# A change to a kernel

A Trainium2 kernel in raw Bass. Each change is traced through the code before it is run; then its result is given, and at the end why.

## The inputs

From the reference program:

~~~python
D_MODEL = 1024
BATCH = 1
SEQ = 2048
DEPTH = 1
DEC_BATCH = 1
DEC_SEQ = 32
PAST_LEN = 128
CHUNK = 64
EPS = 1e-6
LRU_W = D_MODEL // 2
LRU_HEADS = 8
LRU_HD = LRU_W // LRU_HEADS
CONV_W = 4
LRU_C = 8.0
SSM_W = D_MODEL - LRU_W
SSM_H = 16
SSM_G = SSM_W // SSM_H
SSM_P = 64
MIX_W = LRU_W + SSM_W
IN_W = 2 * LRU_W + SSM_W
D_FF = -(-8 * D_MODEL // (3 * 256)) * 256
kernel_name = "hymba_rglru_s5_streaming_step"
~~~

The reference program's inputs, by name, type and shape:

~~~text
x_prompt: float32 [1, 2048, 1024]
x_sample: float32 [1, 32, 1024]
state_conv: float32 [1, 1, 3, 512]
state_lru: float32 [1, 1, 512]
state_ssm_re: float32 [1, 1, 32, 64]
state_ssm_im: float32 [1, 1, 32, 64]
norm_mix: float32 [1, 1024]
w_in: float32 [1, 1024, 1536]
conv_w: float32 [1, 4, 512]
conv_b: float32 [1, 512]
lru_wa: float32 [1, 8, 64, 64]
lru_ba: float32 [1, 512]
lru_wx: float32 [1, 8, 64, 64]
lru_bx: float32 [1, 512]
lru_lambda: float32 [1, 512]
ssm_lambda_re: float32 [1, 32, 64]
ssm_lambda_im: float32 [1, 32, 64]
ssm_b_re: float32 [1, 32, 64, 16]
ssm_b_im: float32 [1, 32, 64, 16]
ssm_c_re: float32 [1, 32, 16, 64]
ssm_c_im: float32 [1, 32, 16, 64]
ssm_d: float32 [1, 512]
ssm_log_dt: float32 [1, 32]
ssm_w_glu: float32 [1, 512, 512]
ssm_b_glu: float32 [1, 512]
norm_lru_out: float32 [1, 512]
norm_ssm_out: float32 [1, 512]
w_out: float32 [1, 1024, 1024]
norm_ffn: float32 [1, 1024]
w_gate: float32 [1, 1024, 2816]
w_up: float32 [1, 1024, 2816]
w_down: float32 [1, 2816, 1024]
norm_final: float32 [1024]
~~~

## The kernel

This version passes the check below. Parts that the changes do not touch are left out, as marked.

~~~python
import math
from contextlib import ExitStack
import concourse.bass as bass
from concourse import mybir
F32 = mybir.dt.float32
F32R = mybir.dt.float32r
ALU = mybir.AluOpType
ACT = mybir.ActivationFunctionType
P = 128
D = 1024
SEQ, DEC_SEQ = 2048, 32
BLOCKS = 1
# ... lines 13 to 15 left out
NB, T = 5, 416
LAST = NB - 1
TPL = SEQ - LAST * T
L = 8
C5, CPL = T // L, TPL // L
W5 = C5 + 2
# ... lines 22 to 24 left out
KL = LRU_W // P
G, HG, NP_ = 32, 16, 64
GP = G // 2
GE = P // HG
D_FF = 2816
NF = D_FF // P
NPAIR = NF // 2
CONV_W = 4
# ... lines 33 to 36 left out
MAGIC = 1.5 * 2.0 ** 23
MAGIC12 = 1.5 * 2.0 ** 11
TWO_PI = 2.0 * math.pi
# ... lines 40 to 43 left out
RING, LEAD_HI, LEAD_LO = 6, 3, 2
assert TPL + TS == T and TPL % L == 0
IN_ORDER = [("us", 0), ("us", 1), ("us", 2), ("us", 3), ("xl", 0), ("xl", 1), ("gl", 0), ("gl", 1),
            ("gl", 2), ("gl", 3), ("xl", 2), ("xl", 3)]
MIXER = [(16, ("sq1", 0)), (16, ("sq1", 1)), (17, ("sq1", 2)), (17, ("sq1", 3)), (21, ("n1", 0)),
# ... lines 49 to 51 left out
         (30, ("la", 0)), (30, ("gl", 3)), (30, ("s5", 0)), (31, ("lb", 0)), (32, ("lc", 0)), (33, ("ld", 0)), (33, ("s5", 1)),
         (34, ("ld", 1)), (34, ("s5", 2)), (34, ("xl", 2)), (35, ("xl", 3)), (35, ("s5", 3)), (36, ("ga", 2)), (36, ("s5", 4)),
# ... lines 54 to 60 stand in the diff
         (64, ("h2", 2)), (64, ("h2", 3))]
# ... lines 62 to 78 stand in the diff
    out = [(kind, 0, j) for kind, j in FIRST] + [("x", 1, 0)]
    for b in range(NB):
# ... lines 81 to 85 left out
        for place, step in enumerate(order):
# ... lines 87 to 106 left out
PREP = {}
for _k, _b, _j in STEPS:
    if _k in ("ck", "bt"):
        PREP[(_k, _j, 0)] = len(PREP)
# ... lines 111 to 117 stand in the diff
        USE[(_k, _b, _j, 1)] = len(USE)
    elif _k == "s5":
# ... lines 120 to 128 left out
def build(nc, a, outs):
    with ExitStack() as ctx:
        def sem(name):
            return ctx.enter_context(nc.semaphore(name))
        def at(name, shape, dt, offset):
            return nc.alloc_sbuf_tensor_at(name, shape, dt, offset=offset)
        top = [(nc.sbuf_base + 31) // 32 * 32]
        def take(nbytes):
            top[0] += (nbytes + 31) // 32 * 32
            return top[0] - (nbytes + 31) // 32 * 32
        def sb(name, shape, dt=F32):
# ... lines 140 to 151 stand in the diff
        w_hl = [at(f"w_hl{i}", [P, 2, U], F32R, R0 + i * 8 * U) for i in range(RING)]
        w_raw = [at(f"w_raw{i}", [P, U], F32, R0 + i * 8 * U + 4 * U) for i in range(RING)]
# ... lines 154 to 156 left out
        xl = sb("xl", [P, T + 2 * (CONV_W - 1)])
        rstd = sb("rstd", [P, T])
        u5 = sb("u5", [P, G, C5])
        x_acc, act_hl = [], []
        for i in range(2):
            if i:
                PR = top[0]
            x_acc.append(sb(f"x_acc{i}", [P, KD, T]))
# ... lines 165 to 183 stand in the diff
        btT = [at(f"btT{i}", [P, GE, P], F32, PT + i * GE * P * 4) for i in range(2)]
        assert PT + 2 * GE * P * 4 <= top[0]
        pz = sb("pz", [P, 20, G])
        p5 = sb("p5", [P, 3, G])
        kf = sb("kf", [P, NPOW])
        jrow = sb("jrow", [P, W5])
        lmask = sb("lmask", [P, W5])
        tau = sb("tau", [P, 3, G])
        rho = sb("rho", [P, G])
        dsk = sb("dsk", [HG, G])
# ... lines 194 to 212 stand in the diff
        SGN, NS2PI, HPI, CL, NCL, N2CL = 0, 1, 2, 4, 8, 12
        def v1(c):
            return vec[:, c:c + 1]
        def sm(c):
            return small[:, c:c + 1]
        par_a, par_b, par_c, consts = sem("par_a"), sem("par_b"), sem("par_c"), sem("consts")
        dt_done, ang_done, pow_done, pl_done = sem("dt_done"), sem("ang_done"), sem("pow_done"), sem("pl_done")
# ... lines 220 to 227 stand in the diff
        m_full, m_free = sem("m_full"), [sem(f"m_free{i}") for i in range(3)]
        gate_full, up_full, dn_full = sem("gate_full"), sem("up_full"), sem("dn_full")
        gate_free, up_free, dn_free = sem("gate_free"), sem("up_free"), sem("dn_free")
        ff_hi, ff_lo = sem("ff_hi"), sem("ff_lo")
        v_step, a_step = sem("v_step"), sem("a_step")
        sq_done, sum_done, rec_done, rstd_done = sem("sq_done"), sem("sum_done"), sem("rec_done"), sem("rstd_done")
        h_made, h_hi, h_lo = sem("h_made"), sem("h_hi"), sem("h_lo")
        conv_done, bx_done, gates_done, q_done = sem("conv_done"), sem("bx_done"), sem("gates_done"), sem("q_done")
# ... lines 236 to 242 stand in the diff
        block = ctx.enter_context(nc.Block())
        def wait_m(eng, key):
            eng.wait_ge(m_full, USE[key] + 1)
            return SH + USE[key] % 3
        def m_freed(key):
            return m_free[USE[key] % 3]
        def wait_evacuated(eng, key):
            eng.wait_ge(m_free[USE[key] % 3], USE[key] // 3 + 1)
# ... lines 251 to 267 left out
        def _(sp):
# ... lines 269 to 272 left out
            def load_unit(u):
# ... lines 274 to 280 left out
                elif kind == "gate":
                    src = a["w_ffn"][j][:, 0:D]
                elif kind == "up":
                    src = a["w_ffn"][j][:, D:2 * D]
                elif kind == "dn":
                    src = a["w_ffn"][(2 * b + j) % NF][:, 2 * D:3 * D]
                else:
                    src = a["w_in"][IN_ORDER.index((kind, j))]
                sp.dma_start(dst, src).then_inc(w_in[u % RING], 16)
            load_x(0)
            for dst, name in ((bc[:], "bc"), (ident[:], "ident"), (dsk[:], "dsk")):
                sp.dma_start(dst, a[name]).then_inc(par_b, 16)
            sp.dma_start(jrow[:], a["jrow"][:, 0:W5]).then_inc(par_b, 16)
# ... lines 294 to 300 stand in the diff
                load_unit(u)
            def load_v(gt):
                t = gt % GP
                sp.dma_start(s5v[gt % 3][:], v_dram[:, 2 * t:2 * t + 2, :]).then_inc(v_in[gt % 3], 16)
# ... lines 305 to 307 left out
            def load_t(gt):
                t, dst = gt % GP, s5t[gt % 4]
# ... lines 310 to 321 left out
            for step in STEPS:
# ... lines 323 to 331 left out
                elif kind == "kt":
                    sp.wait_ge(zero_st, 16 * KL)
# ... lines 334 to 340 stand in the diff
                    sp.wait_ge(g_st, 16 * KL * b) if b else None
                    for s in range(L):
                        sp.dma_start(u5[s * HG:(s + 1) * HG, :, :],
# ... lines 344 to 354 stand in the diff
                        for gt in range(3):
# ... lines 356 to 386 left out
                if step in UNIT:
# ... lines 388 to 398 left out
                    elif kind == "glu":
                        sp.wait_ge(m_full, USE[(*step, 1)] + 1)
                    else:
                        sp.wait_ge(m_full, USE[step] + 1)
# ... lines 403 to 409 stand in the diff
            sp.wait_ge(ylru_done, NB * KL)
# ... lines 411 to 415 left out
        def _(po):
# ... lines 417 to 423 left out
            def sum_up(which, b, m):
                n = SUM_AT[(which, b)]
                po.wait_ge(sq_done, SQ_AT[(which, b)] + m + 1)
                if m == 1:
                    i = NORM_N[(which, b)]
                    if i:
                        k, o = NORMS[i - 1]
                        po.wait_ge(m_full, USE[(k, o, 0)] + 1)
                    if which == "nl":
                        po.wait_ge(ylru_done, KL * (b + 1))
                else:
# ... lines 435 to 440 stand in the diff
                    for m in (2 * j, 2 * j + 1):
# ... lines 442 to 451 left out
                elif kind == "s5" and j < GP:
                    gt, t, s = b * GP + j, j, j % 2
                    tab = s5t[gt % 4]
                    po.wait_ge(w_done, gt + 1)
# ... lines 456 to 494 stand in the diff
            def link(ins):
                links[0] += 1
                ins.then_inc(a_step, 1)
                act.wait_ge(a_step, links[0])
# ... lines 499 to 517 left out
            for step in STEPS:
# ... lines 519 to 523 left out
                if kind == "pa":
                    act.wait_ge(par_a, 64)
                    act.wait_ge(consts, 4)
                    act.activation(pz[:, 0, :], p5[:, 2, :], ACT.Exp).then_inc(dt_done, 1)
                    link(act.activation(pz[:, 16, 0:KL], vec[:, LAM:LAM + KL], ACT.Abs))
# ... lines 529 to 541 stand in the diff
                    for half in range(2):
                        act.wait_ge(bt_prod, 2 * j + half + 1)
# ... lines 544 to 554 stand in the diff
                    if (kind, j) == ("nfs", 0):
# ... lines 556 to 661 left out
        def _(pe):
# ... lines 663 to 666 left out
            def m_bank(key):
                n = USE[key]
                if n >= 3:
                    pe.wait_ge(m_free[n % 3], n // 3)
                return SH + n % 3
# ... lines 672 to 680 left out
            def product(out, u, c0, x, kn, ready=None):
                slot = w_hl[u % RING]
                for k in range(kn):
                    if ready:
                        ready(k)
                    ins = three(out, lambda s: slot[:, s, c0 + k * P:c0 + (k + 1) * P], lambda s: x(s, k), k == 0, k == kn - 1)
# ... lines 687 to 689 left out
            for step in STEPS:
                kind, b, j = step
                if step in UNIT and (kind, j % 2) != ("dn", 1):
# ... lines 693 to 705 stand in the diff
                    for half in range(2):
# ... lines 707 to 713 stand in the diff
                        pe.wait_ge(consts, 4)
                    pe.wait_ge(sum_done, SUM_AT[(kind, b)] + NCH[kind] - 1)
                    bank = m_bank(step)
                    pe.matmul(acc[:, bank, 0:T], ones[:], tmp[:, 2, :], start=True, stop=True).then_inc(m_full, 1)
                elif kind in ("us", "xl", "gl"):
                    bank = m_bank(step)
                    ready = (lambda k: pe.wait_ge(h_lo, h_at("h1", b) + k + 1)) if (kind, j) == ("us", 0) else None
                    product(acc[:, bank, 0:T], UNIT[step], 0, hidden_x(b), KD, ready).then_inc(m_full, 1)
                elif kind == "ga":
                    pe.wait_ge(par_c, 80)
                    pe.wait_ge(conv_done, b * KL + j + 1)
                    for g in range(2):
                        bank = m_bank((*step, g))
                        pe.matmul(acc[:, bank, 0:T], w_gates[:, g, j, :], tmp[:, 4 + j % 2, :], start=True, stop=True)\
                          .then_inc(m_full, 1)
                elif kind == "s5":
                    if j >= 2:
                        o, gt = j - 2, b * GP + j - 2
                        pe.wait_ge(p_done, gt + 1)
                        pe.wait_ge(y_in[gt % 3], 16 * (gt // 3 + 1))
# ... lines 734 to 742 stand in the diff
                        if j == 0:
# ... lines 744 to 761 stand in the diff
                        ready = (lambda k: pe.wait_ge(g_lo, b * KL + k + 1)) if (j, g) == (0, 0) else None
                        product(acc[:, bank, 0:T], UNIT[step], g * KL * P, lambda s, k: act_hl[b % 2][:, s, KL + k, :], KL,
                                ready).then_inc(m_full, 1)
                elif kind == "out":
                    bank = m_bank(step)
                    ready = (lambda k: pe.wait_ge(nrm_lo, 2 * KL * b + k + 1)) if j == 0 else None
                    product(acc[:, bank, 0:T], UNIT[step], 0, hidden_x(b), KD, ready).then_inc(m_full, 1)
                elif kind == "gate":
                    c = chunk(b, j)
                    if c:
# ... lines 772 to 778 stand in the diff
                    c = chunk(b, j)
# ... lines 780 to 796 left out
        def _(v):
            links = [0]
            def link(ins):
                links[0] += 1
                ins.then_inc(v_step, 1)
                v.wait_ge(v_step, links[0])
            def tt(out, x, y, op):
                return v.tensor_tensor(out, x, y, op)
            def stt(out, x, s, y, op0, op1):
                return v.scalar_tensor_tensor(out=out, in0=x, scalar=s, in1=y, op0=op0, op1=op1)
            MUL, ADD, SUB = ALU.mult, ALU.add, ALU.subtract
# ... lines 808 to 815 left out
            def angles():
# ... lines 817 to 827 left out
                link(v.tensor_scalar(z(3), tau[:, 0, :], MAGIC, None, ADD))
                link(v.tensor_scalar(z(3), z(3), MAGIC, None, SUB))
# ... lines 830 to 836 stand in the diff
                lam = vec[:, LAM:LAM + KL]
                link(v.tensor_scalar(t2, e, 2.0, None, ADD))
# ... lines 839 to 849 left out
                v.tensor_scalar(small[:, NCL:NCL + KL], t2, -LRU_C, None, MUL)
# ... lines 851 to 859 stand in the diff
                lr, li = p5[:, 0, :], p5[:, 1, :]
                ni = z(6)
                v.tensor_copy(ni, pw[:, 1, :, 9])
                v.tensor_scalar(z(5), pw[:, 0, :, 9], 1.0, None, SUB)
                tt(z(7), lr, lr, MUL)
                link(tt(z(8), li, li, MUL))
                link(tt(z(7), z(7), z(8), ADD))
                link(v.reciprocal(z(7), z(7)))
                tt(z(8), z(5), lr, MUL)
                link(tt(z(9), ni, li, MUL))
                link(tt(z(8), z(8), z(9), ADD))
                link(tt(z(8), z(8), z(7), MUL))
                tt(z(9), ni, lr, MUL)
                link(tt(z(10), z(5), li, MUL))
# ... lines 874 to 879 stand in the diff
                link(tt(bb[:, 3], bc[:, 0], gh(z(9)), MUL))
# ... lines 881 to 889 stand in the diff
                        pw[:, r, g, k0:k0 + kn].unsqueeze(3).broadcast_to([P, GE, kn, HG]))
            def table(q, kn, out, x, rx, y, ry, k0, op):
# ... lines 892 to 912 stand in the diff
                tt(slot[:, 1, :], w_raw[u % RING][:], slot[:, 0, :].bitcast(F32), SUB).then_inc(w_lo, 1)
# ... lines 914 to 947 left out
            def states(b, t):
                gt, s = b * GP + t, t % 2
                tab = s5t[gt % 4]
# ... lines 951 to 953 left out
# ... lines 954 to 972 stand in the diff
# ... lines 973 to 980 left out
# ... lines 981 to 1023 stand in the diff
                    n = NORM_N[("n1" if kind == "h1" else "n2", b)]
                    gain = G_MIX if kind == "h1" else G_FFN
# ... lines 1026 to 1031 left out
                            h_lo_split(kind, b, k - 1)
                    h_lo_split(kind, b, H_PARTS[j][-1])
                elif kind == "xl":
                    if (b, j) == (0, 0):
                        v.wait_ge(par_c, 80)
                    if j >= 2:
                        v.wait_ge(ylru_done, b * KL + j - 1)
                    wait_evacuated(v, step)
                    ins = v.tensor_copy(xl[:, 0:3], conv_st[:, j, 0, :])
                    if b == LAST:
                        ins = v.tensor_copy(xl[:, 3 + TPL:6 + TPL], conv_st[:, j, 1, :])
# ... lines 1043 to 1052 left out
                elif kind == "lb":
                    for n in (2 * j, 2 * j + 1):
                        v.wait_ge(gates_done, b * KL + n + 1)
                        stt(tmp[:, 4 + n % 2, :], tmp[:, 6 + n % 2, :], 1.0, tmp[:, 4 + n % 2, :], ADD, MUL).then_inc(q_done, 1)
                elif kind == "ld":
# ... lines 1058 to 1068 stand in the diff
                        hl = act_hl[b % 2]
                        tt(tokens(hl[:, 1, KL + n, :]), natural(zs[:, n]), tokens(hl[:, 0, KL + n, :].bitcast(F32)), SUB)\
# ... lines 1071 to 1124 left out
    at = {"xl": 0, "gl": KL, "us": 2 * KL}
# ... lines 1126 to 1178 left out
    y, s5, conv, lru = (np.asarray(r[f"out_{k}"]) for k in ("y", "s5", "conv", "lru"))
# ... lines 1180 to 1189 left out
~~~

## The check

Each version is built for the chip and then run in the instruction-level simulator with its race detector on. The run must end, and the outputs must be finite and agree with the reference within bounds. A version can fail by a data race, a semaphore race, a deadlock, NaN or inf, wrong values, a read of memory that it has not written, or a refusal by the build. The simulator fills memory that was never written with NaN and refuses most reads of bytes that still belong to an earlier tile.

## Change 1, to the kernel above

~~~diff
--- before.py
+++ after.py
@@ -54,7 +54,7 @@
          (37, ("ga", 3)), (37, ("la", 1)), (38, ("lb", 1)), (39, ("s5", 5)), (39, ("s5", 6)), (39, ("lc", 1)), (40, ("ld", 2)),
          (40, ("s5", 7)), (41, ("ld", 3)), (41, ("s5", 8)), (42, ("s5", 9)), (42, ("s5", 10)), (43, ("nls", 0)), (44, ("nls", 1)),
          (45, ("s5", 11)), (45, ("s5", 12)), (46, ("s5", 13)), (46, ("s5", 14)), (47, ("s5", 15)), (48, ("nl", 0)), (48, ("s5", 16)),
-         (49, ("s5", 17)), (49, ("fin", 0)), (49, ("gld", 0)), (51, ("ml", 0)), (51, ("ml", 1)), (52, ("gs", 0)), (53, ("gs", 1)),
+         (49, ("s5", 17)), (49, ("gld", 0)), (51, ("ml", 0)), (51, ("ml", 1)), (52, ("gs", 0)), (53, ("gs", 1)),
          (53, ("glu", 0)), (54, ("glu", 1)), (55, ("ns", 0)), (57, ("ms", 0)), (57, ("ms", 1)),
          (58, ("out", 0)), (58, ("out", 1)), (58, ("out", 2)), (59, ("out", 3)), (59, ("out", 4)), (59, ("out", 5)),
          (60, ("out", 6)), (60, ("out", 7)), (60, ("sq2", 0)), (62, ("n2", 0)), (63, ("h2", 0)), (63, ("h2", 1)),
@@ -62,17 +62,16 @@
 LEAVING = [(4, ("nfs", 0)), (4, ("nfs", 1)), (5, ("nfs", 2)), (5, ("nfs", 3)), (9, ("nf", 0)), (10, ("y", 0)), (10, ("y", 1)),
            (11, ("yst", 0)), (11, ("y", 2)), (12, ("y", 3)), (12, ("yst", 1))]
 X_LOAD = 14
-FIRST = ([("x", 0), ("pa", 0)] + [("sq1", i) for i in range(4)] + [("pb", 0), ("n1", 0)] + [("h1", i) for i in range(4)]
-         + [("us", 0), ("c1", 0), ("us", 1), ("bm", 0), ("ck", 0), ("us", 2), ("bm", 1), ("bt", 0), ("us", 3),
-            ("c2", 0), ("bt", 1), ("xl", 0), ("c1", 1), ("xl", 1), ("bm", 2), ("ck", 1), ("gl", 0), ("ga", 0),
-            ("bm", 3), ("bt", 2), ("gl", 1), ("ga", 1), ("c2", 1), ("bt", 3), ("gl", 2), ("c1", 2), ("gl", 3),
-            ("bm", 4), ("ck", 2), ("pl", 0), ("la", 0), ("bm", 5), ("bt", 4), ("lb", 0), ("c2", 2), ("bt", 5),
-            ("lc", 0), ("c1", 3), ("ld", 0), ("ld", 1), ("bm", 6), ("ck", 3), ("xl", 2), ("bm", 7), ("bt", 6), ("xl", 3),
-            ("c2", 3), ("bt", 7), ("kt", 0), ("tb", 0), ("ga", 2), ("ga", 3), ("zl", 0)]
+FIRST = ([("x", 0), ("pa", 0)] + [("sq1", i) for i in range(4)] + [("w0", 0), ("n1", 0)] + [("h1", i) for i in range(4)]
+         + [("us", 0), ("pb", 0), ("us", 1), ("pc", 0), ("tb", 0), ("us", 2), ("c1", 0), ("us", 3), ("bm", 0), ("ck", 0),
+            ("bt", 0), ("xl", 0), ("c1", 1), ("tb", 1), ("xl", 1), ("bm", 1), ("gl", 0), ("ga", 0), ("ck", 1), ("bt", 1),
+            ("gl", 1), ("ga", 1), ("c1", 2), ("tb", 2), ("gl", 2), ("bm", 2), ("gl", 3), ("ck", 2), ("bt", 2), ("pl", 0),
+            ("la", 0), ("c1", 3), ("tb", 3), ("lb", 0), ("bm", 3), ("lc", 0), ("ck", 3), ("bt", 3), ("ld", 0), ("ld", 1),
+            ("xl", 2), ("kt", 0), ("xl", 3), ("zl", 0), ("ga", 2), ("ga", 3)]
          + [("s5", t) for t in range(4)] + [("la", 1)] + [("s5", t) for t in range(4, 7)] + [("lb", 1)]
          + [("s5", t) for t in range(7, 10)] + [("lc", 1)] + [("s5", t) for t in range(10, 13)] + [("ld", 2), ("ld", 3)]
          + [("s5", t) for t in range(13, GP + 2)]
-         + [("nls", 0), ("nls", 1), ("nl", 0), ("fin", 0), ("gld", 0), ("ml", 0), ("ml", 1), ("gs", 0), ("gs", 1),
+         + [("gld", 0), ("nls", 0), ("nls", 1), ("nl", 0), ("ml", 0), ("ml", 1), ("gs", 0), ("gs", 1),
             ("glu", 0), ("glu", 1), ("ns", 0), ("ms", 0), ("ms", 1)]
          + [("out", d) for d in range(KD)] + [("sq2", 0), ("n2", 0)] + [("h2", i) for i in range(4)])
 def steps():
@@ -111,7 +110,7 @@
         PREP[(_k, _j, 1)] = len(PREP)
 USE = {}
 for _k, _b, _j in STEPS:
-    if _k in ("us", "xl", "gl", "out", "n1", "nl", "ns", "n2", "nf", "fin"):
+    if _k in ("us", "xl", "gl", "out", "n1", "nl", "ns", "n2", "nf"):
         USE[(_k, _b, _j)] = len(USE)
     elif _k in ("ga", "glu"):
         USE[(_k, _b, _j, 0)] = len(USE)
@@ -140,12 +139,10 @@
             return at(name, shape, dt, take(4 * math.prod(shape[1:])))
         ones = sb("ones", [P, P])
         ident = sb("ident", [P, P])
-        swap = sb("swap", [P, P])
         w_gates = sb("w_gates", [P, 2, KL, P])
         vec = sb("vec", [P, 68])
         small = sb("small", [P, 20])
         carry5 = sb("carry5", [P, G, 2])
-        fin5 = sb("fin5", [P, 2, 2, G])
         conv_st = sb("conv_st", [P, KL, 2, CONV_W - 1])
         lru_st = sb("lru_st", [P, KL, 2])
         R0 = take(RING * 2 * U * 4)
@@ -165,19 +162,21 @@
             act_hl.append(sb(f"act_hl{i}", [P, 2, KD, T], F32R))
         f_g = sb("f_g", [P, 2, T])
         ff_hl = sb("ff_hl", [P, 3, 2, T], F32R)
-        s5v = [sb(f"s5v{i}", [P, 2, 2 * P]) for i in range(3)]
-        s5y = [sb(f"s5y{i}", [P, 2, 3 * P]) for i in range(3)]
+        s5v = [sb(f"s5v{i}", [P, 2, P]) for i in range(3)]
+        s5y = [sb(f"s5y{i}", [P, 2, 2 * P]) for i in range(3)]
         s5t = [sb(f"s5t{i}", [P, 3, 2, W5]) for i in range(4)]
         LOW = top[0]
         s5prod = sb("s5prod", [P, 2, 2, 2, C5])
         s5in = sb("s5in", [P, 2, 2, W5])
-        s5w = sb("s5w", [P, 2, 2, W5])
+        s5w = sb("s5w", [P, 2, 2, 2, W5])
         s5p = sb("s5p", [P, 2, 2, 2, W5])
+        s5x = sb("s5x", [P, 2, 2, W5])
         END = top[0]
         assert END <= nc.sbuf_usable_end, (END, nc.sbuf_usable_end)
         top[0] = PR
         bc = sb("bc", [P, 4, G, HG])
         bb = sb("bb", [P, 4, G, HG])
+        BB3 = top[0] - G * HG * 4
         pw = sb("pw", [P, 3, G, NPOW])
         PT = top[0]
         pt = [sb(f"pt{i}", [P, G, NPOW]) for i in range(4)]
@@ -194,19 +193,16 @@
         dd = sb("dd", [HG, G, HG])
         zero = sb("zero", [HG, GE, 7 * HG])
         kj = [sb(f"kj{i}", [HG, GE, 8, HG]) for i in range(2)]
-        RES = top[0]
-        res = [sb(f"res{i}", [P, GE, 9, HG]) for i in range(4)]
-        rt = sb("rt", [P, GE, 9, HG])
-        tb = [at(f"tb{i}", [P, G, W5], F32, RES + i * G * W5 * 4) for i in range(3)]
-        trho = at("trho", [P, G, W5], F32, PR)
-        assert RES + 3 * G * W5 * 4 <= top[0] <= LOW, (top[0], LOW)
+        c1t, bmt, rt = [sb(n, [P, GE, 9, HG]) for n in ("c1t", "bmt", "rt")]
+        tq = [at("tq0", [P, GE, W5], F32, BB3)] + [sb(f"tq{i}", [P, GE, W5]) for i in (1, 2)]
+        assert top[0] <= LOW, (top[0], LOW)
         acc = ctx.enter_context(nc.psum_tensor("acc", [P, 8, 512], F32))
         GATE, UP, DN, SH = 0, 1, 2, 5
         z_dram = nc.dram_tensor("z_dram", (2, KL, GE, HG, L, C5), F32).ap()
         g_dram = nc.dram_tensor("g_dram", (2, L, HG, G, C5), F32).ap()
         k_dram = nc.dram_tensor("k_dram", (HG, G, 15 * HG), F32).ap()
-        v_dram = nc.dram_tensor("v_dram", (P, G, 2 * P), F32).ap()
-        y_dram = nc.dram_tensor("y_dram", (P, G, 3 * P), F32).ap()
+        v_dram = nc.dram_tensor("v_dram", (P, G, P), F32).ap()
+        y_dram = nc.dram_tensor("y_dram", (P, G, 2 * P), F32).ap()
         t_dram = nc.dram_tensor("t_dram", (P, GP, 3, 2, W5), F32).ap()
         G_MIX, G_FFN, G_FIN, G_LRU, G_SSM = 0, 8, 16, 24, 28
         B_A, B_X, B_GLU, CONV, CONVB, LAM = 32, 36, 40, 44, 60, 64
@@ -220,8 +216,9 @@
         c1_done, c1_st, ck_prod, kj_free, kj_done = sem("c1_done"), sem("c1_st"), sem("ck_prod"), sem("kj_free"), sem("kj_done")
         k_st, zero_st, kt_st = [sem(f"k_st{i}") for i in range(2)], sem("zero_st"), sem("kt_st")
         bm_done, btT_done, v_st = sem("bm_done"), sem("btT_done"), [sem(f"v_st{i}") for i in range(2)]
-        bt_prod, c2_done, c2_st = sem("bt_prod"), sem("c2_done"), sem("c2_st")
-        tab_done, cos_done, sin_done, trho_done, t_st = sem("tab_done"), sem("cos_done"), sem("sin_done"), sem("trho_done"), sem("t_st")
+        bt_prod, rho_done = sem("bt_prod"), sem("rho_done")
+        tq_step, tab_done, cos_done, sin_done, trho_done = [sem(n) for n in ("tq_step", "tab_done", "cos_done", "sin_done", "trho_done")]
+        t_st, tau_done, bb_done = [sem(f"t_st{i}") for i in range(3)], sem("tau_done"), sem("bb_done")
         x_in = [sem(f"x_in{i}") for i in range(2)]
         w_in = [sem(f"w_in{i}") for i in range(RING)]
         w_hi, w_lo = sem("w_hi"), sem("w_lo")
@@ -236,7 +233,7 @@
         sqrt_done, ylru_done = sem("sqrt_done"), sem("ylru_done")
         z_st, u_in = sem("z_st"), sem("u_in")
         v_in, y_in, t_in = [[sem(f"{n}_in{i}") for i in range(k)] for n, k in (("v", 3), ("y", 3), ("t", 4))]
-        w_done, p_made, p_done = sem("w_done"), sem("p_made"), sem("p_done")
+        w_done, p_made, x_made, p_done = sem("w_done"), sem("p_made"), sem("x_made"), sem("p_done")
         g_st, ys_in, g_hi, g_lo, yssm_done = sem("g_st"), sem("ys_in"), sem("g_hi"), sem("g_lo"), sem("yssm_done")
         nrm, nrm_hi, nrm_lo = sem("nrm"), sem("nrm_hi"), sem("nrm_lo")
         y_done, y_st, st_out = sem("y_done"), [sem(f"y_st{i}") for i in range(2)], sem("st_out")
@@ -294,7 +291,7 @@
             sp.dma_start(lmask[:], a["lmask"][:, 0:W5]).then_inc(par_b, 16)
             for u in range(3):
                 load_unit(u)
-            for dst, name in ((w_gates[:], "w_gates"), (swap[:], "swap"), (carry5[:], "carry5"),
+            for dst, name in ((w_gates[:], "w_gates"), (carry5[:], "carry5"),
                               (conv_st[:], "conv_st"), (lru_st[:], "lru_st")):
                 sp.dma_start(dst, a[name]).then_inc(par_c, 16)
             for u in range(3, RING):
@@ -334,7 +331,7 @@
                     sp.wait_ge(k_st[0], 32)
                     sp.wait_ge(k_st[1], 32)
                     for s in range(L):
-                        sp.dma_start(y_dram[s * HG:(s + 1) * HG, :, 2 * P:3 * P],
+                        sp.dma_start(y_dram[s * HG:(s + 1) * HG, :, P:2 * P],
                                      k_dram[:, :, (7 - s) * HG:(7 - s) * HG + P]).then_inc(kt_st, 16)
                 elif kind == "zl":
                     sp.wait_ge(z_st, 16 * (b + 1))
@@ -344,11 +341,11 @@
                                      z_dram[b % 2][:, :, :, s, :].rearrange("e g h c -> h (e g) c")).then_inc(u_in, 16)
                     if b == 0:
                         sp.wait_ge(c1_st, 64)
-                        sp.wait_ge(c2_st, 64)
-                        sp.wait_ge(v_st[0], 64)
-                        sp.wait_ge(v_st[1], 64)
+                        sp.wait_ge(v_st[0], 32)
+                        sp.wait_ge(v_st[1], 32)
                         sp.wait_ge(kt_st, 16 * L)
-                        sp.wait_ge(t_st, 48)
+                        for n in range(3):
+                            sp.wait_ge(t_st[n], 64)
                         for gt in range(2):
                             load_v(gt)
                             load_t(gt)
@@ -403,7 +400,7 @@
                     for n in freed:
                         if n + RING < NU:
                             load_unit(n + RING)
-            wait_evacuated(sp, ("fin", LAST, 0))
+            sp.wait_ge(p_done, NB * GP)
             sp.dma_start(outs["s5"], carry5[:]).then_inc(st_out, 16)
             sp.wait_ge(conv_done, NB * KL)
             sp.dma_start(outs["conv"], conv_st[:]).then_inc(st_out, 16)
@@ -435,6 +432,7 @@
                     po.wait_ge(sum_done, n + m - 1)
                 po.tensor_tensor(tmp[:, 2, :], tmp[:, 6, :] if m == 1 else tmp[:, 2, :], tmp[:, 6 + m % 2, :], ALU.add)\
                   .then_inc(sum_done, 1)
+            made_n = [0]
             for kind, b, j in STEPS:
                 if kind in ("sq1", "nls", "nfs"):
                     which = {"sq1": "n1", "nls": "nl", "nfs": "nf"}[kind]
@@ -456,39 +454,65 @@
                     if gt >= 2:
                         n = gt - 2
                         po.wait_ge(m_full, USE[("y5", n // GP, n % GP)] + 1)
+                    po.tensor_tensor(s5p[:, s], s5w[:, s], tab[:, 0:2], ALU.mult).then_inc(p_made, 1)
+                    po.wait_ge(p_made, gt + 1)
                     cols = [((0, W5), (0, W5))] if b < LAST else \
                         [((0, CPL), (0, CPL)), ((CPL, C5), (CPL + 1, W5 - 1)), ((C5, W5), (CPL, W5))]
-                    for n, ((p0, p1), (c0, c1)) in enumerate(cols):
+                    for (p0, p1), (c0, c1) in cols:
                         step = 1 if p1 - p0 == c1 - c0 else c1 - c0 - 1
-                        ins = po.tensor_tensor(s5p[:, s, :, :, p0:p1],
-                                               s5w[:, s, :, c0:c1:step].unsqueeze(1).broadcast_to([P, 2, 2, p1 - p0]),
-                                               tab[:, 0:2, :, c0:c1:step], ALU.mult)
-                    ins.then_inc(p_made, 1)
-                    po.wait_ge(p_made, gt + 1)
-                    if t == 0 and b:
-                        po.wait_ge(m_full, USE[("fin", b - 1, 0)] + 1)
-                    po.tensor_copy(fin5[:, :, :, 2 * t:2 * t + 2], s5p[:, s, :, :, C5:W5].rearrange("p v q s -> p v s q"))\
-                      .then_inc(p_done, 1)
+                        ins = po.tensor_tensor(s5x[:, s, :, p0:p1], s5p[:, s, 0, :, c0:c1:step], s5p[:, s, 1, :, c0:c1:step],
+                                               ALU.subtract)
+                    ins.then_inc(x_made, 1)
+                    po.wait_ge(x_made, gt + 1)
+                    ends = 1 + (b == LAST)
+                    po.tensor_copy(carry5[:, 2 * t:2 * t + 2, 0:ends], s5x[:, s, :, C5:C5 + ends]).then_inc(p_done, 1)
                 elif kind == "c1":
                     po.wait_ge(c1_done, j + 1)
-                    po.dma_start(y_dram[:, j * GE:(j + 1) * GE, 0:P], res[0][:, :, 1:9, :].rearrange("p g t h -> p g (t h)"))\
+                    po.dma_start(y_dram[:, j * GE:(j + 1) * GE, 0:P], c1t[:, :, 1:9, :].rearrange("p g t h -> p g (t h)"))\
                       .then_inc(c1_st, 16)
                 elif kind == "ck":
+                    po.wait_ge(kj_free, 2 * j + 2)
+                    po.wait_ge(bb_done, 1)
+                    po.tensor_tensor(kj[j % 2][:, :, 0, :], kj[j % 2][:, :, 0, :], dd[:, j * GE:(j + 1) * GE, :], ALU.add)\
+                      .then_inc(kj_done, 1)
                     po.wait_ge(kj_done, j + 1)
                     po.dma_start(k_dram[:, j * GE:(j + 1) * GE, 7 * HG:15 * HG], kj[j % 2][:].rearrange("h g j c -> h g (j c)"))\
                       .then_inc(k_st[j % 2], 16)
                 elif kind == "bt":
-                    q, m = divmod(j, 2)
                     po.wait_ge(btT_done, 2 * (j + 1))
-                    po.dma_start(v_dram[:, q * GE:(q + 1) * GE, m * P:(m + 1) * P], btT[m][:]).then_inc(v_st[m], 16)
-                elif kind == "c2":
-                    po.wait_ge(c2_done, j + 1)
-                    po.dma_start(y_dram[:, j * GE:(j + 1) * GE, P:2 * P],
-                                 res[3][:, :, 0:8, :].rearrange("p g t h -> p g (t h)")).then_inc(c2_st, 16)
+                    po.dma_start(v_dram[:, j * GE:(j + 1) * GE, :], btT[j % 2][:]).then_inc(v_st[j % 2], 16)
                 elif kind == "tb":
-                    for n, (done, src) in enumerate(((cos_done, tb[1]), (sin_done, tb[2]), (trho_done, trho))):
-                        po.wait_ge(done, 1)
-                        po.dma_start(t_dram[:, :, n], src[:].rearrange("p (t q) c -> p t q c", q=2)).then_inc(t_st, 16)
+                    def made(ins):
+                        made_n[0] += 1
+                        ins.then_inc(tq_step, 1)
+                        po.wait_ge(tq_step, made_n[0])
+                    g = slice(j * GE, (j + 1) * GE)
+                    if j == 0:
+                        po.wait_ge(tau_done, 1)
+                        po.wait_ge(rho_done, 1)
+                        po.wait_ge(bb_done, 1)
+                        po.wait_ge(par_b, 80)
+                    for n in range(3):
+                        if j:
+                            po.wait_ge(t_st[n], 16 * j)
+                    def wide(x):
+                        return x.unsqueeze(2).broadcast_to([P, GE, W5])
+                    jb = jrow[:].unsqueeze(1).broadcast_to([P, GE, W5])
+                    po.tensor_tensor(tq[0][:], jb, wide(tau[:, 1, g]), ALU.mult)
+                    made(po.tensor_tensor(tq[1][:], jb, wide(tau[:, 2, g]), ALU.mult))
+                    made(po.tensor_tensor(tq[2][:], tq[0][:], tq[1][:], ALU.add))
+                    made(po.tensor_scalar(tq[2][:], tq[2][:], MAGIC, None, ALU.add))
+                    made(po.tensor_scalar(tq[2][:], tq[2][:], MAGIC, None, ALU.subtract))
+                    made(po.tensor_tensor(tq[0][:], tq[0][:], tq[2][:], ALU.subtract))
+                    made(po.tensor_tensor(tq[0][:], tq[0][:], tq[1][:], ALU.add))
+                    po.tensor_scalar(tq[0][:], tq[0][:], 0.49999997, -0.49999997, ALU.min, ALU.max).then_inc(tab_done, 1)
+                    po.wait_ge(sin_done, j + 1)
+                    po.tensor_tensor(tq[0][:], lmask[:].unsqueeze(1).broadcast_to([P, GE, W5]), wide(rho[:, g]), ALU.mult)\
+                      .then_inc(trho_done, 1)
+                    for n, (done, src) in enumerate(((cos_done, tq[1]), (sin_done, tq[2]), (trho_done, tq[0]))):
+                        po.wait_ge(done, j + 1)
+                        po.dma_start(t_dram[:, j * GE // 2:(j + 1) * GE // 2, n],
+                                     src[:].rearrange("p (t q) c -> p t q c", q=2)).then_inc(t_st[n], 16)
         @block.scalar
         def _(act):
             links = [0]
@@ -529,13 +553,21 @@
                     act.activation(pz[:, 17, 0:KL], pz[:, 16, 0:KL], ACT.Exp, scale=-1.0).then_inc(dt_done, 1)
                 elif kind == "pb":
                     act.wait_ge(ang_done, 1)
-                    act.activation(rho[:], pz[:, 1, :], ACT.Exp, scale=float(L))
+                    act.activation(rho[:], pz[:, 1, :], ACT.Exp, scale=float(L)).then_inc(rho_done, 1)
                     link(act.activation(pt[2][:], pt[1][:], ACT.Exp))
                     act.activation(pt[3][:], pt[0][:], ACT.Sin)
                     link(act.activation(pt[1][:], pt[0][:], ACT.Abs))
                     act.activation(pt[0][:], pt[1][:], ACT.Sin, bias=sm(HPI), scale=-1.0).then_inc(pow_done, 1)
+                elif kind == "w0":
                     for u in range(LEAD_HI):
                         weight_hi(u)
+                elif kind == "ck":
+                    if j >= 2:
+                        act.wait_ge(k_st[j % 2], 16 * (j // 2))
+                    for half in range(2):
+                        act.wait_ge(ck_prod, 2 * j + half + 1)
+                        act.activation(kj[j % 2][:, 4 * half:4 * half + 4].rearrange("p g j h -> p (g j h)"),
+                                       acc[0:HG, PREP[("ck", j, half)] % 5, :], ACT.Copy).then_inc(kj_free, 1)
                 elif kind == "bt":
                     if j >= 2:
                         act.wait_ge(v_st[j % 2], 16 * (j // 2))
@@ -544,11 +576,11 @@
                         act.activation(btT[j % 2][:, 4 * half:4 * half + 4, :].rearrange("p g c -> p (g c)"),
                                        acc[:, PREP[("bt", j, half)] % 5, :], ACT.Copy).then_inc(btT_done, 1)
                 elif kind == "tb":
-                    act.wait_ge(tab_done, 1)
-                    link(act.activation(tb[2][:], tb[0][:], ACT.Abs))
-                    act.activation(tb[1][:], tb[2][:], ACT.Sin, bias=sm(HPI), scale=-TWO_PI).then_inc(cos_done, 1)
-                    act.wait_ge(cos_done, 1)
-                    act.activation(tb[2][:], tb[0][:], ACT.Sin, scale=sm(NS2PI)).then_inc(sin_done, 1)
+                    act.wait_ge(tab_done, j + 1)
+                    link(act.activation(tq[2][:], tq[0][:], ACT.Abs))
+                    act.activation(tq[1][:], tq[2][:], ACT.Sin, bias=sm(HPI), scale=-TWO_PI).then_inc(cos_done, 1)
+                    act.wait_ge(cos_done, j + 1)
+                    act.activation(tq[2][:], tq[0][:], ACT.Sin, scale=sm(NS2PI)).then_inc(sin_done, 1)
                 elif kind in ("sq1", "nls", "nfs"):
                     if (kind, j) == ("sq1", 0):
                         act.wait_ge(x_in[b % 2], 16 * (b // 2 + 1))
@@ -693,13 +725,11 @@
                     pe.wait_ge(w_lo, UNIT[step] + (2 if kind == "dn" else 1))
                 if kind == "ck":
                     pe.wait_ge(c1_done, j + 1)
-                    if j == 0:
-                        pe.wait_ge(par_b, 80)
                     for half in range(2):
                         bank = prep_bank(("ck", j, half))
                         for g in range(4 * half, 4 * half + 4):
                             ins = pe.matmul(acc[0:HG, bank, (g % 4) * P:(g % 4 + 1) * P], bb[:, 0, j * GE + g, :],
-                                            res[0][:, g, 0:8, :].rearrange("p t h -> p (t h)"), start=True, stop=True)
+                                            c1t[:, g, 0:8, :].rearrange("p t h -> p (t h)"), start=True, stop=True)
                         ins.then_inc(ck_prod, 1)
                 elif kind == "bt":
                     pe.wait_ge(bm_done, j + 1)
@@ -707,7 +737,7 @@
                         bank = prep_bank(("bt", j, half))
                         for g in range(4 * half, 4 * half + 4):
                             ins = pe.transpose(acc[:, bank, (g % 4) * P:(g % 4 + 1) * P],
-                                               res[1 + j % 2][:, g, 0:8, :].rearrange("p t h -> p (t h)"), ident[:])
+                                               bmt[:, g, 0:8, :].rearrange("p t h -> p (t h)"), ident[:])
                         ins.then_inc(bt_prod, 1)
                 elif kind in ("n1", "nl", "ns", "n2", "nf"):
                     if step == ("n1", 0, 0):
@@ -734,9 +764,8 @@
                         bank = m_bank(("y5", b, o))
                         for q in range(2):
                             out, par = acc[:, bank, q * C5:(q + 1) * C5], s5y[gt % 3]
-                            pe.matmul(out, par[:, q, 2 * P:3 * P], u5[:, 2 * o + q, :], start=True, stop=False)
-                            pe.matmul(out, par[:, q, 0:P], s5p[:, o % 2, 0, q, 0:C5], start=False, stop=False)
-                            ins = pe.matmul(out, par[:, q, P:2 * P], s5p[:, o % 2, 1, q, 0:C5], start=False, stop=True)
+                            pe.matmul(out, par[:, q, P:2 * P], u5[:, 2 * o + q, :], start=True, stop=False)
+                            ins = pe.matmul(out, par[:, q, 0:P], s5x[:, o % 2, q, 0:C5], start=False, stop=True)
                         ins.then_inc(m_full, 1)
                     if j < GP:
                         gt = b * GP + j
@@ -744,18 +773,10 @@
                             pe.wait_ge(u_in, 16 * L * (b + 1))
                         pe.wait_ge(v_in[gt % 3], 16 * (gt // 3 + 1))
                         bank = m_bank(("v5", b, j))
-                        for v in range(2):
-                            for q in range(2):
-                                n = 2 * v + q
-                                ins = pe.matmul(acc[:, bank, n * C5:(n + 1) * C5], s5v[gt % 3][:, q, v * P:(v + 1) * P],
-                                                u5[:, 2 * j + q, :], start=True, stop=True)
+                        for q in range(2):
+                            ins = pe.matmul(acc[:, bank, q * C5:(q + 1) * C5], s5v[gt % 3][:, q, :], u5[:, 2 * j + q, :],
+                                            start=True, stop=True)
                         ins.then_inc(m_full, 1)
-                elif kind == "fin":
-                    pe.wait_ge(p_done, GP * (b + 1))
-                    bank = m_bank(step)
-                    pe.matmul(acc[:, bank, 0:2 * G], ident[:], fin5[:, 0].rearrange("p s g -> p (s g)"), start=True, stop=False)
-                    pe.matmul(acc[:, bank, 0:2 * G], swap[:], fin5[:, 1].rearrange("p s g -> p (s g)"), start=False, stop=True)\
-                      .then_inc(m_full, 1)
                 elif kind == "glu":
                     for g in range(2):
                         bank = m_bank((*step, g))
@@ -772,7 +793,7 @@
                         pe.wait_ge(gate_free, c)
                     else:
                         pe.wait_ge(kj_free, 2 * KL)
-                        pe.wait_ge(btT_done, 4 * KL)
+                        pe.wait_ge(btT_done, 2 * KL)
                     ready = (lambda k: pe.wait_ge(h_lo, h_at("h2", b) + k + 1)) if j == 0 else None
                     product(acc[:, GATE, 0:T], UNIT[step], 0, hidden_x(b), KD, ready).then_inc(gate_full, 1)
                 elif kind == "up":
@@ -830,7 +851,7 @@
                 link(tt(tau[:, 0, :], tau[:, 0, :], z(3), SUB))
                 link(v.tensor_scalar(z(3), tau[:, 0, :], MAGIC12, None, ADD))
                 link(v.tensor_scalar(tau[:, 1, :], z(3), MAGIC12, None, SUB))
-                link(tt(tau[:, 2, :], tau[:, 0, :], tau[:, 1, :], SUB))
+                tt(tau[:, 2, :], tau[:, 0, :], tau[:, 1, :], SUB).then_inc(tau_done, 1)
             def softplus():
                 v.wait_ge(dt_done, 2)
                 e, t2, w2, po_ = (pz[:, n, 0:KL] for n in (17, 18, 19, 16))
@@ -851,9 +872,8 @@
                 v.tensor_scalar(small[:, N2CL:N2CL + KL], t2, -2.0 * LRU_C, None, MUL).then_inc(pl_done, 1)
             def gh(x):
                 return x.unsqueeze(2).broadcast_to([P, G, HG])
-            def weights_of_inputs():
+            def gains():
                 v.wait_ge(pow_done, 1)
-                v.wait_ge(par_b, 80)
                 tt(pw[:, 0], pt[2][:], pt[0][:], MUL)
                 link(tt(pw[:, 1], pt[2][:], pt[3][:], MUL))
                 link(v.tensor_scalar(pw[:, 2], pw[:, 1], sm(SGN), None, MUL))
@@ -874,6 +894,8 @@
                 link(tt(z(9), z(9), z(10), SUB))
                 link(tt(z(9), z(9), z(7), MUL))
                 link(v.tensor_scalar(z(9), z(9), sm(SGN), None, MUL))
+            def weights_of_inputs():
+                v.wait_ge(par_b, 80)
                 tt(bb[:, 0], bc[:, 0], gh(z(8)), MUL)
                 link(tt(bb[:, 2], bc[:, 1], gh(z(9)), MUL))
                 tt(bb[:, 1], bc[:, 1], gh(z(8)), MUL)
@@ -881,9 +903,8 @@
                 link(tt(bb[:, 0], bb[:, 0], bb[:, 2], ADD))
                 link(tt(bb[:, 1], bb[:, 1], bb[:, 3], SUB))
                 link(v.tensor_scalar(bb[:, 2], bc[:, 2], sm(SGN), -1.0, MUL, MUL))
-                link(v.tensor_scalar(bb[:, 3], bc[:, 3], sm(SGN), None, MUL))
                 tt(dd[:], ident[0:HG, 0:HG].unsqueeze(1).broadcast_to([HG, G, HG]),
-                   dsk[:].unsqueeze(2).broadcast_to([HG, G, HG]), MUL)
+                   dsk[:].unsqueeze(2).broadcast_to([HG, G, HG]), MUL).then_inc(bb_done, 1)
             def powers(x, q, r, k0, kn):
                 g = slice(q * GE, (q + 1) * GE)
                 return (x[:, g, :].unsqueeze(2).broadcast_to([P, GE, kn, HG]),
@@ -892,21 +913,6 @@
                 tt(out[:, :, 0:kn], *powers(x, q, rx, k0, kn), MUL)
                 link(tt(rt[:, :, 0:kn], *powers(y, q, ry, k0, kn), MUL))
                 return tt(out[:, :, 0:kn], out[:, :, 0:kn], rt[:, :, 0:kn], op)
-            def phases():
-                v.wait_ge(c1_st, 64)
-                v.wait_ge(c2_st, 64)
-                v.wait_ge(bt_prod, 16)
-                jb = jrow[:].unsqueeze(1).broadcast_to([P, G, W5])
-                tt(tb[0][:], jb, tau[:, 1, :].unsqueeze(2).broadcast_to([P, G, W5]), MUL)
-                link(tt(tb[1][:], jb, tau[:, 2, :].unsqueeze(2).broadcast_to([P, G, W5]), MUL))
-                link(tt(tb[2][:], tb[0][:], tb[1][:], ADD))
-                link(v.tensor_scalar(tb[2][:], tb[2][:], MAGIC, None, ADD))
-                link(v.tensor_scalar(tb[2][:], tb[2][:], MAGIC, None, SUB))
-                link(tt(tb[0][:], tb[0][:], tb[2][:], SUB))
-                link(tt(tb[0][:], tb[0][:], tb[1][:], ADD))
-                v.tensor_scalar(tb[0][:], tb[0][:], 0.49999997, -0.49999997, ALU.min, ALU.max).then_inc(tab_done, 1)
-                tt(trho[:], lmask[:].unsqueeze(1).broadcast_to([P, G, W5]),
-                   rho[:].unsqueeze(2).broadcast_to([P, G, W5]), MUL).then_inc(trho_done, 1)
             def weight_lo(u):
                 v.wait_ge(w_hi, u + 1)
                 slot = w_hl[u % RING]
@@ -954,19 +960,24 @@
                 if gt >= 2:
                     v.wait_ge(p_done, gt - 1)
                 parts = s5_parts(b)
-                made = acc[:, bank, 0:4 * C5].rearrange("p (v q c) -> p v q c", v=2, q=2)
+                made = acc[:, bank, 0:2 * C5].rearrange("p (q c) -> p q c", q=2)
                 for (c0, c1), (w0, w1) in parts:
-                    ins = tt(s5prod[:, s, :, :, c0:c1], made[:, :, :, c0:c1], tab[:, 0:2, :, w0:w1], MUL)
+                    tt(s5prod[:, s, 0, :, c0:c1], made[:, :, c0:c1], tab[:, 0, :, w0:w1], MUL)
+                for to, of in ((slice(0, NP_), slice(NP_, P)), (slice(NP_, P), slice(0, NP_))):
+                    for (c0, c1), (w0, w1) in parts:
+                        ins = tt(s5prod[to, s, 1, :, c0:c1], made[of, :, c0:c1], tab[of, 1, :, w0:w1], MUL)
                 ins.then_inc(m_freed(key), 1)
                 wait_evacuated(v, key)
                 for (c0, c1), (w0, w1) in parts:
-                    tt(s5in[:, s, :, w0:w1], s5prod[:, s, 0, :, c0:c1], s5prod[:, s, 1, :, c0:c1], ADD)
+                    tt(s5in[:, s, :, w0:w1], s5prod[:, s, 0, :, c0:c1], s5prod[:, s, 1, :, c0:c1], SUB)
                 ins = v.tensor_copy(s5in[:, s, :, 0:1], carry5[:, 2 * t:2 * t + 2, 0:1])
                 if b == LAST:
                     ins = v.tensor_copy(s5in[:, s, :, CPL + 1:CPL + 2], carry5[:, 2 * t:2 * t + 2, 1:2])
                 link(ins)
-                v.tensor_tensor_scan(s5w[:, s].rearrange("p q c -> p (q c)"), tab[:, 2].rearrange("p q c -> p (q c)"),
-                                     s5in[:, s].rearrange("p q c -> p (q c)"), 0.0, MUL, ADD).then_inc(w_done, 1)
+                link(v.tensor_tensor_scan(s5w[:, s, 0].rearrange("p q c -> p (q c)"), tab[:, 2].rearrange("p q c -> p (q c)"),
+                                          s5in[:, s].rearrange("p q c -> p (q c)"), 0.0, MUL, ADD))
+                v.tensor_copy(s5w[0:NP_, s, 1], s5w[NP_:P, s, 0])
+                v.tensor_copy(s5w[NP_:P, s, 1], s5w[0:NP_, s, 0]).then_inc(w_done, 1)
             hidden = []
             for step in STEPS:
                 kind, b, j = step
@@ -981,43 +992,26 @@
                 if kind == "pa":
                     v.wait_ge(par_a, 64)
                     angles()
-                elif kind == "pb":
-                    weights_of_inputs()
+                elif kind == "w0":
                     for u in range(LEAD_LO):
                         weight_lo(u)
+                elif kind == "pb":
+                    gains()
+                elif kind == "pc":
+                    weights_of_inputs()
                 elif kind == "pl":
                     softplus()
                 elif kind == "c1":
                     if j:
                         v.wait_ge(c1_st, 16 * j)
                         v.wait_ge(ck_prod, 2 * j)
-                        v.wait_ge(c2_done, j)
-                    table(j, 9, res[0], bb[:, 2], 0, bc[:, 3], 1, 8, SUB).then_inc(c1_done, 1)
-                elif kind == "ck":
-                    if j >= 2:
-                        v.wait_ge(k_st[j % 2], 16 * (j // 2))
-                    for half in range(2):
-                        v.wait_ge(ck_prod, 2 * j + half + 1)
-                        v.tensor_copy(kj[j % 2][:, 4 * half:4 * half + 4].rearrange("p g j h -> p (g j h)"),
-                                      acc[0:HG, PREP[("ck", j, half)] % 5, :]).then_inc(kj_free, 1)
-                    v.wait_ge(kj_free, 2 * j + 2)
-                    tt(kj[j % 2][:, :, 0, :], kj[j % 2][:, :, 0, :], dd[:, j * GE:(j + 1) * GE, :], ADD).then_inc(kj_done, 1)
+                        v.wait_ge(bm_done, j)
+                    table(j, 9, c1t, bb[:, 2], 0, bc[:, 3], 1, 8, SUB).then_inc(c1_done, 1)
                 elif kind == "bm":
-                    q, m = divmod(j, 2)
-                    if j >= 2:
-                        v.wait_ge(bt_prod, 2 * (j - 1))
-                    if m:
-                        v.wait_ge(bm_done, j)
-                    else:
-                        v.wait_ge(c1_done, q + 1)
-                    table(q, 8, res[1 + m], bb[:, m], 0, bb[:, 1 - m], 2, 0, (ADD, SUB)[m]).then_inc(bm_done, 1)
-                elif kind == "c2":
                     if j:
-                        v.wait_ge(c2_st, 16 * j)
-                    v.wait_ge(bm_done, 2 * j + 2)
-                    table(j, 8, res[3], bb[:, 3], 0, bc[:, 2], 1, 9, SUB).then_inc(c2_done, 1)
-                elif kind == "tb":
-                    phases()
+                        v.wait_ge(bt_prod, 2 * j)
+                    v.wait_ge(c1_done, j + 1)
+                    table(j, 8, bmt, bb[:, 0], 0, bb[:, 1], 2, 0, ADD).then_inc(bm_done, 1)
                 elif kind in ("n1", "nl", "ns", "n2", "nf"):
                     reciprocal_mean(step)
                 elif kind in ("h1", "h2"):
@@ -1058,11 +1052,6 @@
                     scan(b, j)
                 elif kind == "s5" and j < GP:
                     states(b, j)
-                elif kind == "fin":
-                    bank = wait_m(v, step)
-                    for s in range(1 + (b == LAST)):
-                        ins = v.tensor_copy(carry5[:, :, s:s + 1], acc[:, bank, s * G:(s + 1) * G].unsqueeze(2))
-                    ins.then_inc(m_freed(step), 1)
                 elif kind == "gs":
                     for n in (2 * j, 2 * j + 1):
                         v.wait_ge(g_hi, b * KL + n + 1)
~~~

### Trace

1. Hunks in order.
 - MIXER drops `("fin", 0)`. FIRST is reordered, with `w0`, `pc` and four `tb` steps; `c2` goes and only four `bm`/`bt` remain.
 - USE loses "fin", which changes the bank sequence SH + n % 3.
 - `swap` and `fin5` go. `s5v` and `s5y` shrink, `s5w` doubles, `s5x` and `BB3` are new.
 - `c1t`, `bmt` and `tq` replace `res`, `tb` and `trho`. `v_dram` and `y_dram` narrow.
 - Semaphores: `rho_done`, `tq_step`, `t_st` (now a list), `tau_done`, `bb_done`, `x_made` come in; `c2_done`, `c2_st` go out.
 - SP: the parameter load list loses `swap`; the kt column moves; the zl counts change; the s5 output waits on `p_done`.
 - Pool: s5 makes `s5x` and `carry5`; ck adds `dd`; bt is simpler; tb builds the tables.
 - ACT: ck evacuation, `w0`, four `tb`.
 - PE: ck, bt, y5 and v5 rewired; fin removed; the gate wait is 2 * KL.
 - Vector: `tau_done`, `gains` split from `weights_of_inputs`, `phases` gone, half-swapped products, swapped copies of w, fin gone.

2. Space under the overlay. Above PR up to LOW: x_acc1 13312, act_hl1 26624, f_g 3328, ff_hl 9984, s5v 3072, s5y 6144, s5t 4 × 1312 = 5248. The sum is 67712. Prep side, with NPOW = 17 (the highest power index used is 8 + 9 - 1 = 16): bc 8192, bb 8192, pw 6528, pt 8704, pz to dsk 4128, dd 2048, zero 3584, kj 8192, three tables 13824, tq1 and tq2 3456. The sum is 66848, which is 864 under LOW. The line that sets NPOW is left out; the old layout had 1248 to spare on the same count. The assert holds at 17. END falls: s5w and s5x add 1728, while s5v and s5y give back 6144.

3. Does tq0 overwrite live bytes? It takes 8 × 54 × 4 = 1728 of the 2048 bytes of `bb[:, 3]`. The last reader is `link(tt(bb[:, 1], bb[:, 1], bb[:, 3], SUB))`, and `bb_done` comes two instructions later. Pool waits `bb_done` before its first tq write. c1 reads bb2 and bc3, bm reads bb0 and bb1, so nobody reads bb3 again.

4. Table handshake, j = 0, 1, 3. Pool waits `t_st[n]` for 16 * j (0, 16, 48), builds tq0 and increments `tab_done`. ACT waits j + 1, takes Abs into tq2, cosine into tq1, waits `cos_done`, then sine into tq2. Pool waits `sin_done` before overwriting tq0. The DMA slice 4j:4j+4 holds four pairs, matching eight groups. Each `t_st[n]` ends at 64, as SP waits. The par_b wait is 80: bc, ident, dsk, jrow, lmask are five times 16.

5. c1t, bmt and rt. c1 j waits `c1_st` 16j, `ck_prod` 2j and `bm_done` j; bm j waits `bt_prod` 2j and `c1_done` j + 1. Every rewrite has its readers covered. `v_st` reaches 32 each from four bt steps, `kj_free` reaches 8 and `btT_done` 8 = 2 * KL. The body of `prep_bank` is left out, so its bank wait cannot be judged.

6. Half-swapped arithmetic. The old second product used the swapped vector times tab1, whose sign is opposite in the two halves. Now the upper output half is Im * (-sin), and SUB gives re cos + im sin; the lower is im cos - re sin. Same value. On the way out, w cos - swap(w) * tab1 gives re cos - im sin, which is what `swap` times fin1 used to add. Both inputs of each half product start at the same partition, and only one of them is in PSUM, so the quadrant hazard of the Trainium skill's VectorE page does not arise.

7. Carry. For b < LAST, column C5 = 52 of `s5x` goes to `carry5[..., 0:1]`. For LAST, CPL = 48 and the slice 48:54:5 gives columns 48 and 53, placed at 52 and 53, so both ends are right. Vector reads the carry at gt after waiting `p_done` gt - 1, and the writer gt - 16 needs gt - 15, which is covered.

8. Removed transfers and their waits. The list was w_gates, swap, carry5, conv_st, lru_st: five transfers, each `.then_inc(par_c, 16)`, 80 in all. It is now `((w_gates[:], "w_gates"), (carry5[:], "carry5"), (conv_st[:], "conv_st"), (lru_st[:], "lru_st"))`: four, giving 64. Who waits? Vector, at `if (b, j) == (0, 0): v.wait_ge(par_c, 80)` under "xl", and PE, at `pe.wait_ge(par_c, 80)` under "ga". No hunk touches either line.

9. Can another increment bring par_c to 80? The printed loads beside it feed par_b and w_in, and the load loop is followed directly by `for u in range(3, RING)` and `load_unit`, then `load_v`. The old total matched 80 exactly with the five listed. The Trainium skill's DMA page states that a completed DMA brings its semaphore 16, whatever its shape, so four transfers stop at 64. No printed line supplies the missing 16.

10. Following it. Vector runs c1, bm and its other early steps, reaches ("xl", 0, 0) and blocks for ever at 64 < 80. c1 1 is never computed; PE stops at ck 1 on `pe.wait_ge(c1_done, 2)` if not earlier, and Pool and ACT starve behind it. Even without Vector's wait, PE would block at ("ga", 0, 0). This is independent of timing.

11. Remaining places. x_made and p_made each count one per gt. The y5 matmul on `s5x` waits `p_done` gt + 1, which follows x_made. Output `s5` waits NB * GP = 80 copies, exactly the count produced.

12. Weighing. The table build, the space and the rotation all hold on the printed lines. The stale count on par_c is certain on every schedule and is met early in the first block, before any output exists. The forecast is a hang with Vector waiting on par_c.

Verdict before the run: it deadlocks (chance of passing: 3 in 100).

### Result

The version deadlocked.

~~~text
DeadlockException: Deadlock detected!
simulate(): machine quiescent with 9 timeline(s) still parked — deadlock:
  Core 0: DVE is stuck at I-19136 (EventSemaphore, just before kernel.py:1034): par_c (Sem102) is 64 and must be >= 80. Everything found on this core that adds to it has run; SP I-142 (DMACopy, kernel.py:296) is the last in program order.
  Core 0: PE is stuck at I-6112 (EventSemaphore, just before kernel.py:757): par_c (Sem102) is 64 and must be >= 80. Everything found on this core that adds to it has run; SP I-142 (DMACopy, kernel.py:296) is the last in program order.
  Core 0: PL is stuck at I-1876 (DMACopy, kernel.py:471): c1_done (Sem108) is 1 and must be >= 2. DVE I-19153 (TensorTensor, kernel.py:825) would add 1, but comes 10 instructions after I-19136, where DVE is stuck; 2 more instructions would add to it.
  Core 0: SP is stuck at I-164 (DMACopy, kernel.py:286): m_full (Sem143) is 8 and must be >= 11. PE I-6113 (Matmult, kernel.py:757) would add 1, but comes 1 instruction after I-6112, where PE is stuck; 336 more instructions would add to it.
  Core 0: ACT is stuck at I-3046 (Activation, kernel.py:580): tab_done (Sem124) is 1 and must be >= 2. PL I-1893 (TensorScalarPtr, kernel.py:508) would add 1, but comes 9 instructions after I-1876, where PL is stuck; 2 more instructions would add to it.
~~~

## Trying a fix

Step 8 found this fault: DVE waits `par_c` at `("xl", 0, 0)` and PE at `("ga", 0, 0)`, each with 64 against 80. The message lists five of nine parked timelines; PL, SP and ACT starve behind them. Both waits must count the four remaining transfers.

~~~diff
--- before.py
+++ after.py
@@ -751,5 +751,5 @@
                     product(acc[:, bank, 0:T], UNIT[step], 0, hidden_x(b), KD, ready).then_inc(m_full, 1)
                 elif kind == "ga":
-                    pe.wait_ge(par_c, 80)
+                    pe.wait_ge(par_c, 64)
                     pe.wait_ge(conv_done, b * KL + j + 1)
                     for g in range(2):
@@ -1028,5 +1028,5 @@
                 elif kind == "xl":
                     if (b, j) == (0, 0):
-                        v.wait_ge(par_c, 80)
+                        v.wait_ge(par_c, 64)
                     if j >= 2:
                         v.wait_ge(ylru_done, b * KL + j - 1)
~~~

Four transfers of 16 give 64, so both waits pass only when `w_gates`, `carry5`, `conv_st` and `lru_st` have all landed; no transfer is left uncounted. No space or order changes. The remaining risk is a second fault behind the hang: the bank waits in `prep_bank` are left out, and the new table and state paths have not run to the end. The printed handshakes for them balance, so a pass is likely. Chance of passing: 86 in 100.

The patched version passed the check.

The run confirms the cause: with both waits at 64 the check passes, which also settles the forecast's doubts about `prep_bank` and the table and state paths for the check, though not for a chip, where the patched version was not run. The patch cures the fault: each wait still covers all four loads. It gives up no overlap and no part of the change. No other printed wait on `par_c` needs mending.

## Why change 1 failed

The rule comes from the code: a wait for at least a count must be reachable by the increments that remain. Before the change the load of `swap` supplied 16 of the 80, so the same two lines could pass. A chip would hang too (not run): the Trainium skill's page on hangs names unsatisfiable waits as a cause.

The trace in hindsight. Steps 8 and 9 decided it, and they hold.

Step 10 left the place of PE open with "if not earlier", and PE did stop before ck 1. In FIRST, ("ga", 0) stands before ("ck", 1), and the message has PE at `par_c`, after eight `m_full` increments: n1, four us, two xl, one gl.

Step 2 rested on the left-out `NPOW`, so the space does not hold "on the printed lines" alone, as step 12 has it; step 5 left `prep_bank` open. The patched version passes with only the two waits altered, which settles the fit of the space and the bank waits for the check, though not the figure of 864 bytes, along with the rotation and the carry.

To carry over. When a change removes increments of a semaphore, whether of a transfer or of an engine's instruction, add up those that remain (16 for each transfer here) and compare the total with every wait on that semaphore, on every engine, including waits the diff does not show.
